# A change to a kernel

A Trainium2 kernel in raw Bass. Each change is traced through the code before it is run; then its result is given, and at the end why.

## The inputs

From the reference program:

~~~python
D_MODEL = 2048
BATCH = 1
SEQ = 256
DEPTH = 2
W_CONV = D_MODEL // 2
HEAD_DIM = 64
N_Q_HEADS = (D_MODEL // 2) // HEAD_DIM
N_KV_HEADS = N_Q_HEADS // 4
GQA_GROUP = N_Q_HEADS // N_KV_HEADS
W_ATT = N_Q_HEADS * HEAD_DIM
W_KV = N_KV_HEADS * HEAD_DIM
W_MIX = W_CONV + W_ATT
IN_SPLITS = [W_CONV, W_CONV, W_CONV, W_ATT, W_KV, W_KV, W_ATT]
W_IN = sum(IN_SPLITS)
CONV_WIDTH = 31
CONV_PAD = CONV_WIDTH // 2
WINDOW = 128
BLK = 128
NUM_BUCKETS = 32
MAX_DISTANCE = 128
PLE_DIM = 256
EPS = 1e-6
NEG = -1e30
DEPTH_2 = 1
D_MIX = D_MODEL
RWKV_HEAD = 64
RWKV_WIDTH = D_MIX // 2
RWKV_HEADS = RWKV_WIDTH // RWKV_HEAD
DECAY_LORA = 64
AAA_LORA = 64
GATE_LORA = 160
GN_EPS = 64e-5
QK_NOPE = 128
QK_ROPE = 64
V_HEAD = 128
MLA_WIDTH = D_MIX - RWKV_WIDTH
MLA_HEADS = MLA_WIDTH // V_HEAD
Q_LORA = 512
KV_LORA = 512
ROPE_THETA = 10000.0
Q_BLOCK = 128
D_FF = 5632
CONV_W = 3
NORM_EPS = 1e-6
NEG_INF = -1e30
D_IN = sum(IN_SPLITS_2)
_drawn_inputs = setup_inputs
def setup_inputs(seed=0):
    out = dict(first_inputs(seed))
    for name, value in second_inputs(seed + 1).items():
        if name != "x":
            out[name + "_2"] = value
    return out
def setup_inputs(seed=0):
    import zlib
    import numpy as np
    out = dict(_drawn_inputs(seed))
    spreads = {}
    factors = {'norm_g': 4.811,
     'conv_b': 3.686,
     'cln_g': 6.134,
     'cln_b': 7.198,
     'sink': 8.0,
     'pe_g': 3.612,
     'rwkv_w2_2': 32.399,
     'rwkv_k_k_2': 15.575,
     'rwkv_gn_w_2': 11.149,
     'rwkv_gn_b_2': 31.183,
     'mla_q_norm_g_2': 8.0,
     'mla_kv_norm_g_2': 5.586,
     'ffn_conv_b_2': 19.193,
     'rwkv_k_a_2': 3.38,
     'ffn_norm_g_2': 5.172}
    for name, (base, spread) in spreads.items():
        noise = np.random.default_rng([zlib.crc32(name.encode()), seed]).standard_normal(out[name].shape)
        drawn = base * np.exp(spread * noise) if base else spread * noise
        out[name] = jnp.asarray(drawn.astype(out[name].dtype))
    for name, factor in factors.items():
        out[name] = (out[name] * factor).astype(out[name].dtype)
    return out
~~~

## The kernel

This version passes the check below. Parts that the changes do not touch are left out, as marked.

~~~python
import numpy as np
from contextlib import ExitStack
import concourse.bass as bass
from concourse import mybir
F32 = mybir.dt.float32
F32R = mybir.dt.float32r
I32 = mybir.dt.int32
ALU = mybir.AluOpType
ACT = mybir.ActivationFunctionType
AX = mybir.AxisListType
P = 128
D = 2048
T = 256
KB = D // P
DEPTH = 2
HEADS, KV_HEADS, DH = 16, 4, 64
TAPS, PAD = 31, 15
# ... lines 18 to 20 left out
UNIT = 2048
# ... lines 22 to 24 left out
RING, LEAD = 4, 2
MLA_H, NOPE, ROPE, VH = 8, 128, 64, 128
FF_KB = 5632 // P
FF_CHUNKS = (32, 12)
RW_B = 8
CH = 32
NCH = T // CH
GN_EPS = 64e-5
# ... lines 33 to 37 left out
UNITS = []
# ... lines 39 to 45 left out
NU = len(UNITS)
COLS = {}
def _cols():
    at = 0
# ... lines 50 to 62 left out
        self.sem = ctx.enter_context(nc.semaphore(name))
# ... lines 64 to 66 left out
    def passed(self, n):
        self.base += n
    def ahead(self, n):
        now = Sig.__new__(Sig)
        now.sem, now.base = self.sem, self.base
        self.base += n
        return now
class Stage:
    def __init__(self):
        self.sp = self.act = self.v = self.pool = self.pe = lambda eng: None
    def sync(self, f):
        self.sp = f
    def scalar(self, f):
        self.act = f
    def vector(self, f):
        self.v = f
    def gpsimd(self, f):
        self.pool = f
    def tensor(self, f):
        self.pe = f
# ... lines 87 to 89 left out
    def start(self, eng):
        self.eng, self.n = eng, 0
        return self
    def end(self):
        self.sig.passed(self.n)
        self.n = 0
# ... lines 96 to 106 left out
def program(nc, xT, pT, weights, params, sinks, rel_bias, lora, positions, consts, onehot, band_mask, masks, inv_freq, table, chunk_mats, out):
    ctx = ExitStack()
    with ctx:
        word = 0
        def place(name, shape, dtype=F32, at=None):
            nonlocal word
            n = int(np.prod(shape[1:]))
            n = (n + 7) // 8 * 8
            if at is None:
                at, word = word, word + n
            assert 4 * (at + n) <= room, (name, at + n, room // 4)
            return nc.alloc_sbuf_tensor_at(name, list(shape), dtype, offset=base + 4 * at)
# ... lines 119 to 133 left out
        sq = place("sq", [P, T])
        t0 = place("t0", [P, T + 8])
        t1 = place("t1", [P, T + 8])
        t2 = place("t2", [P, T + 8])
# ... lines 138 to 142 left out
        area = word
        opnd = [place("opA", [P, KB, 2 * T], F32R), place("opB", [P, KB, 2 * T], F32R)]
        arena = word
        arena_n = room // 4 - arena
        ps = ctx.enter_context(nc.psum_tensor("ps", [P, 8, 512], F32))
        def par_of(name, l=0):
            at, n = COLS[name, l]
            return par[:, at:at + n]
# ... lines 151 to 154 left out
        hi_done, lo_done, mm_done, ev_done = sig("hi_done"), sig("lo_done"), sig("mm_done"), sig("ev_done")
        dve_chain, act_chain, pool_chain = Chain(sig("dve_step")), Chain(sig("act_step")), Chain(sig("pool_step"))
# ... lines 157 to 159 left out
        def load_unit(sp, u, x=None):
            r = u % RING
            sp.dma_start(raw[:, r, :], weights[u if x is None else x, :, :]).then_inc(raw_in[r].sem, 16)
        def spread(x, n, at=1):
# ... lines 164 to 167 left out
        def sp_unit(sp, u0, j, i=0):
            sp.wait_ge(mm_done.sem, 4 * i + (u0 + j + 1))
            load_unit(sp, u0 + j + RING, None if isinstance(i, int) and i == 0 else 4 * i + (u0 + j + RING))
        def act_split(act, u0, j, i=0):
            v = u0 + j + LEAD
            act.wait_ge(raw_in[v % RING].sem, 16 * i + 16 * (v // RING + 1))
            act.activation(whi[:, v % RING, :], raw[:, v % RING, :], ACT.Copy).then_inc(hi_done.sem, 1)
        def dve_split(v_, u0, j, i=0, width=UNIT):
            v = u0 + j + LEAD
            v_.wait_ge(hi_done.sem, 4 * i + (v + 1))
            v_.tensor_tensor(wlo(v % RING, 0, width), raw[:, v % RING, 0:width], whi[:, v % RING, 0:width].bitcast(F32),
                             ALU.subtract).then_inc(lo_done.sem, 1)
        def pool_split(pool, u0, j, i=0):
            v = u0 + j + LEAD
            pool.wait_ge(hi_done.sem, 4 * i + (v + 1))
            pool.tensor_tensor(wlo(v % RING), raw[:, v % RING, :], whi[:, v % RING, :].bitcast(F32),
                               ALU.subtract).then_inc(lo_done.sem, 1)
# ... lines 185 to 190 left out
        crossed = place("crossed", [P, 2, T], at=area + 2 * KB * 2 * T + 40 * T)
        def both_halves(pe, u, b, w0, op, k, start, stop):
            s = u % RING
            cross = ps[:, b, :], whi[:, s, w0:w0 + P], op[:, k, :]
            if not stop:
                pe.matmul(*cross, start=start, stop=False)
            mm = pe.matmul(ps[:, b, 0:T], wlo(s, w0, w0 + P), op[:, k, 0:T], start=False, stop=False)
# ... lines 198 to 206 stand in the diff
            if need == 1 or start:
                pe.wait_ge(ev_done.sem, 4 * i + (u + 2 - need))
            b = u % 2 if bank is None else bank
            for n, k in enumerate(order or range(kb)):
                if ready is not None:
                    pe.wait_ge(*ready(k0 + k + 1))
# ... lines 213 to 217 left out
        def units(eng, u0, n, body, chain=None, per=0, head=0):
# ... lines 219 to 236 left out
                def _(sp):
                    for stage in stages:
                        stage.sp(sp)
                @block.scalar
                def _(act):
                    for stage in stages:
                        stage.act(act)
                @block.vector
                def _(v):
                    for stage in stages:
                        stage.v(v)
                @block.gpsimd
                def _(pool):
                    for stage in stages:
                        stage.pool(pool)
                @block.tensor
                def _(pe):
                    for stage in stages:
                        stage.pe(pe)
# ... lines 256 to 276 left out
            def _(sp):
                sp.dma_start(par[:, :], params).then_inc(par_in.sem, 16)
                for q in range(4):
                    sp.dma_start(quarters(hT, q), xT[4 * q:4 * q + 4, :, :].rearrange("k p t -> p k t")).then_inc(x_in[q].sem, 16)
                    if q < 2:
                        load_unit(sp, q)
                for dst, src in ((ones[:, :], consts[1, :, :]), (ident[:, :], consts[0, :, :]), (head_ones[:, :], consts[2, :, :]),
                                 (sink_b[:, :], sinks.to_broadcast([P, DEPTH * HEADS])),
                                 (rb[:, :], rel_bias), (oh[:, :], onehot), (bm[:, :], band_mask.to_broadcast([HEADS, 512]))):
                    sp.dma_start(dst, src).then_inc(loaded.sem, 16)
                load_unit(sp, 2)
                load_unit(sp, 3)
# ... lines 289 to 323 left out
            def _(pool):
                pool.memset(small[:, 2:3], 0.0).then_inc(sq_done.sem, 1)
            @block.tensor
            def _(pe):
                pe.wait_ge(*loaded(112))
                pe.matmul(ps[0:HEADS, 2, :], rb[:, :], oh[:, :], start=True, stop=True).then_inc(table_mm.sem, 1)
# ... lines 330 to 333 left out
        def stat_pe(pe, stat, bank=7):
            pe.matmul(ps[:, bank, 0:T], ones[:, :], ssq[:, :], start=True, stop=True).then_inc(stat[0].sem, 1)
        def stat_dve(v, stat, bank=7):
# ... lines 337 to 377 left out
        ml, wi, ch, no = {}, {}, {}, {}
        def reuse_front_semaphores():
# ... lines 380 to 387 stand in the diff
        def phase_front(l, u0, op, nxt, ready=None, summed=None):
            conv_w = par_of("conv_w", l).rearrange("p (c k) -> p c k", k=TAPS + 1)
# ... lines 390 to 397 left out
            read = cross_read.ahead(36)
# ... lines 399 to 436 left out
                    act.activation(ps[:, 6, 0:T], src, ACT.Tanh, scale=0.5).then_inc(fr["gate"].sem, 1)
# ... lines 438 to 460 left out
                    act.activation(nxt[:, CB + h, 0:T], ps[:, 7, 0:T], ACT.Copy).then_inc(fr["hi"].sem, 1)
# ... lines 462 to 566 left out
                    v.scalar_tensor_tensor(dst, ps[:, 6, 0:T], 1.0, src, ALU.add, ALU.mult).then_inc(fr["gated"].sem, 1)
# ... lines 568 to 610 left out
                    v.tensor_tensor(dst, o, spread(s[:, 24:28].rearrange("p (e q) -> p e q", e=2), DH, 3), ALU.mult).then_inc(fr["normed"].sem, 1)
# ... lines 612 to 616 left out
                    v.scalar_tensor_tensor(ps[:, 7, 0:T], ps[:, 4, T:2 * T], 0.5, bz_s[:, h % 3, :], ALU.mult, ALU.mult).then_inc(fr["mixed"].sem, 1)
                def low_part(h):
                    v.wait_ge(*fr["hi"](h + 1))
                    v.tensor_tensor(nxt[:, CB + h, T:2 * T], ps[:, 7, 0:T], nxt[:, CB + h, 0:T].bitcast(F32), ALU.subtract).then_inc(fr["lo"].sem, 1)
# ... lines 621 to 660 left out
                        v.scalar_tensor_tensor(y_ln[:, :, :], spread(ps[:, 5, 0:T], CB), -1.0 / (CB * P), y_ln[:, :, :], ALU.mult, ALU.add).then_inc(fr["centred"].sem, 1)
                    if m == 39:
                        v.wait_ge(*fr["var_mm"](2))
                        v.tensor_scalar(t2[:, 0:T], ps[:, 5, T:2 * T], 1.0 / (CB * P), EPS, ALU.mult, ALU.add).then_inc(fr["var"].sem, 1)
# ... lines 665 to 697 left out
            def _(pool):
                pool.wait_ge(lo_done.sem, u0 + LEAD)
                units(pool, u0, 44, lambda j, i, m: pool_split(pool, u0, j, i))
# ... lines 701 to 806 left out
        def residual_step(v, link, c, add, nxt, gain, new, written, summed):
            if summed is not None:
                v.wait_ge(summed.sem, summed.base + c)
            v.tensor_tensor(t3[:, 0:T], hT[:, c, :], add, ALU.add).then_inc(new.sem, 1)
            v.wait_ge(new.sem, new.base + c + 1)
            if nxt is not None and gain is not None:
                link(v.tensor_scalar(nxt[:, c, 0:T], t3[:, 0:T], gain[:, c, :], None, ALU.mult))
                v.scalar_tensor_tensor(nxt[:, c, T:2 * T], t3[:, 0:T], gain[:, c, :], nxt[:, c, 0:T].bitcast(F32), ALU.mult, ALU.subtract).then_inc(written.sem, 1)
            elif nxt is not None:
                link(v.tensor_scalar(nxt[:, c, 0:T], t3[:, 0:T], 1.0, None, ALU.mult))
                v.tensor_tensor(nxt[:, c, T:2 * T], t3[:, 0:T], nxt[:, c, 0:T].bitcast(F32), ALU.subtract).then_inc(written.sem, 1)
            if nxt is None and gain is not None:
                link(v.tensor_scalar(hT[:, c, :], t3[:, 0:T], gain[:, c, :], None, ALU.mult))
# ... lines 820 to 826 stand in the diff
                stat = stat_here()
                e_squared, e_summed = e_sqd.ahead(KB), e_sumd.ahead(KB)
            if gain is not None:
                gain = gain.rearrange("p (c o) -> p c o", o=1)
            second_gain = par_of("final_g").rearrange("p (c o) -> p c o", o=1)
            last4 = u0 + n_units == NU
            new = h_new.ahead(KB)
            written = nx_done.ahead(KB) if nxt is not None else None
            squared, summed = (sq_new.ahead(KB), sq_done.ahead(KB)) if squares else (None, None)
            head = 4 if ready is not None else 0
            read = cross_read.ahead(KB) if wide else None
# ... lines 838 to 840 left out
            def _(sp):
                units(sp, u0, n_units - 4 * last4, lambda j, i, m: sp_unit(sp, u0, j, i))
# ... lines 843 to 852 stand in the diff
                        if isinstance(i, int) and m == 0:
                            act.wait_ge(ev_done.sem, u0 + 2)
                        act.wait_ge(mm_done.sem, 4 * i + (u0 + j + 1))
                        act.activation(t1[:, 0:T], ps[:, (u0 + j) % 2, 0:T], ACT.Tanh, scale=0.5).then_inc(ev_done.sem, 1)
                def square(j, i):
                    c = i * 4 + j
                    act.wait_ge(new.sem, new.base + 4 * i + j + 1)
                    act.wait_ge(summed.sem, summed.base + 4 * i + j)
                    if squares == 2:
                        act.activation(sq2[:, 0, :], t3[:, 0:T], ACT.Square)
                        act.activation(sq2[:, 1, :], t3[:, 0:T], ACT.Square, scale=second_gain[:, c, :]).then_inc(squared.sem, 1)
                    else:
                        act.activation(sq[:, :], t3[:, 0:T], ACT.Square).then_inc(squared.sem, 1)
                def e_square(j, i, m):
                    body(j, i, m)
                    for x in range(2):
                        n = 8 * i + 2 * j + x if not isinstance(i, int) else 2 * m + x
                        act.activation(e_sq[:, n, :], e_raw[:, n, :], ACT.Square, scale=2.0).then_inc(e_squared.sem, 1)
                if e_gain is not None:
                    act.wait_ge(*e_front["odd_read"](8))
# ... lines 873 to 883 left out
            def _(v):
                link = dve_chain.start(v)
                if squares == 2:
# ... lines 887 to 893 stand in the diff
                        if e_gain is not None and j >= 8:
                            for x in range(2):
# ... lines 896 to 898 left out
                        if gated:
                            v.wait_ge(ev_done.sem, 4 * i + (u + 3))
                            link(v.scalar_tensor_tensor(t2[:, 0:T], t1[:, 0:T], 1.0, e_raw[:, c, :], ALU.add, ALU.mult))
                            residual_step(v, link, c, t2[:, 0:T], nxt, gain, new, written, summed)
# ... lines 903 to 909 stand in the diff
                            v.wait_ge(mm_done.sem, 4 * i + (u + 1))
                            residual_step(v, link, c, ps[:, ((u + flip * per_block) // per_block) % 2, 0:T], nxt, gain, new, written, summed)
                            v.memset(small[:, 1:2], 0.0).then_inc(ev_done.sem, per_block)
                steps = (2 if nxt is not None else 1) + (1 if gated or wide else 0)
                if e_gain is not None:
                    units(v, u0, 8, body, link, steps * 4)
                    stat_dve(v, stat)
                    units(v, u0 + 8, 8, lambda j, i, m: body(j + 8, i, m + 8), link, steps * 4)
                else:
                    units(v, u0, n_units - 4 * last4, body, link, steps * 4 // per_block)
                    if last4:
                        for m in range(n_units - 4, n_units):
                            body(m, 0, m)
                link.end()
            @stage.gpsimd
            def _(pool):
# ... lines 926 to 939 left out
                def body(c, i):
                    pool.wait_ge(squared.sem, squared.base + c + 1)
                    pool.tensor_tensor(total, total, part, ALU.add).then_inc(summed.sem, 1)
                    pool.wait_ge(summed.sem, summed.base + c + 1)
# ... lines 944 to 947 left out
            def _(pe):
                def body(j, i, m):
# ... lines 950 to 955 stand in the diff
                    units(pe, u0, 8, body, head=4)
                    pe.wait_ge(*e_summed(KB))
                    stat_pe(pe, stat)
                    units(pe, u0 + 8, 8, lambda j, i, m: body(j + 8, i, m + 8))
                else:
                    units(pe, u0, n_units, body, head=head)
# ... lines 962 to 964 left out
        r_, k_, v_ = uS[:, 0:8, :], uS[:, 8:16, :], uS[:, 16:24, :]
        wa, g0, g1 = uS[:, 24, :], uS[:, 25, :], uS[:, 26, :]
# ... lines 967 to 970 left out
        kk = place("kk", [P, RW_B, T], at=area + 8 * T)
        bonus = place("bonus", [P, RW_B, T], at=area + 16 * T)
# ... lines 973 to 1074 left out
                    act.activation(k_inv[:, :], k_inv[:, :], ACT.Ln).then_inc(mx["ln"].sem, 1)
# ... lines 1076 to 1176 left out
            def _(pool):
                pool.wait_ge(lo_done.sem, last + 4)
                for m in range(3, UP_UNITS):
                    pool_split(pool, u0, IN2_UNITS + m - LEAD)
                    if m == 4:
                        for c in range(4):
                            pool.wait_ge(*mx["lat_hi"](5 + c))
                            pool.tensor_tensor(c_q[:, c, T:2 * T], latent[:, 4 + c, :], c_q[:, c, 0:T].bitcast(F32), ALU.subtract).then_inc(mx["lat_lo"].sem, 1)
                pool.wait_ge(*mx["sol_out"](16))
                pool.memset(lower[:, 0:16, :], 0.0)
# ... lines 1187 to 1252 left out
                    v.scalar_tensor_tensor(chunks, chunks, -1.0, e_pos[:, :, 0:CH], ALU.mult, ALU.mult).then_inc(mx["ready"].sem, 1)
# ... lines 1254 to 1402 left out
                    mm.then_inc(mx["sums"].sem, 1)
# ... lines 1404 to 1470 left out
        def head_sums(pe, src, half):
            for n in range(4 * half, 4 * half + 4):
                mm = pe.matmul(ps[:, 2 + n // 2, (n % 2) * T:(n % 2) * T + T], head_ones[:, :], src[:, n, :], start=True, stop=True)
            mm.then_inc(rw_p.sem, 1)
        sums = ps[:, 2:6, :].rearrange("p b (c t) -> p (b c) t", c=2)
        rw_a, rw_v, rw_p = sig("rwkv_a"), sig("rwkv_v"), sig("rwkv_p")
        smm = place("smm", [P, 2, 3, P], at=word_rows)
        pTm = place("pTm", [P, 2, 3, P], at=word_rows + 3 * T)
        y_mla = place("y_mla", [P, MLA_H, T], at=spare)
        def phase_mla():
            scale = (NOPE + ROPE) ** -0.5
            with nc.Block() as block:
                @block.gpsimd
                def _(pool):
                    pool.memset(lower[:, 16:32, :], 0.0).then_inc(mx["cleared"].sem, 1)
                @block.sync
                def _(sp):
                    sp.wait_ge(*mx["cleared"](1))
                    for c in range(4):
                        sp.dma_start(lower[32 * c:32 * c + 32, :, 32 * c:32 * c + 32],
                                     chunk_mats[32 * c:32 * c + 32, :, :].rearrange("i s t -> s i t")).then_inc(mx["sol_in"].sem, 16)
                    sp.wait_ge(*mx["sol_in"](64))
# ... lines 1493 to 1539 left out
                def _(v):
# ... lines 1541 to 1556 left out
                        v.tensor_scalar(smm[:, h % 2, 1:3, :], smm[:, h % 2, 1:3, :], s[:, 11:12], None, ALU.mult).then_inc(ml["normed"].sem, 1)
                    def store(h):
                        v.wait_ge(*ml["outT"](h + 1))
                        v.tensor_copy(y_mla[:, h, :], ps[:, 6 + h % 2, 0:T]).then_inc(ml["stored"].sem, 1)
# ... lines 1561 to 1574 left out
        stage0 = arena + 27 * T
        tokA = place("tokA", [P, 2, 2, P], at=stage0)
# ... lines 1577 to 1583 stand in the diff
                def _(pool):
                    for pair in range(RW_B):
                        factor = spread(pc[:, pair, :], CH, 2).rearrange("p (s c) t -> p s c t", s=2)
                        for x, src in enumerate((a_gate, k_)):
# ... lines 1588 to 1593 stand in the diff
                        pair, sc = items[n]
                        t = slice(sc * P, sc * P + P)
                        if n:
                            pe.wait_ge(*wi["tok_read"](n))
                        pe.wait_ge(*wi["ends"](pair + 1))
# ... lines 1599 to 1601 left out
                    def scores(n):
                        pair, sc = items[n]
# ... lines 1604 to 1672 left out
                def _(v):
# ... lines 1674 to 1680 left out
                    for n, (pair, sc) in enumerate(items):
# ... lines 1682 to 1686 left out
                        v.tensor_copy(kk[:, pair, t], ps[:, 5, 3 * P:4 * P]).then_inc(wi["ry_read"].sem, 1)
                        for half in range(2):
                            v.wait_ge(*wi["mn"](2 * n + half + 1))
                            for c in (2 * half, 2 * half + 1):
                                v.scalar_tensor_tensor(step_m[:, pair, sc, c, :], eye2[:, :], pc[:, pair, 4 * sc + c:4 * sc + c + 1], ps[:, 6 * half + c % 2, 0:DH],
                                                       ALU.mult, ALU.add)
                                ins = v.tensor_copy(held[:, c, :], ps[:, 6 * half + c % 2, DH:P])
                            ins.then_inc(wi["mn_read"].sem, 1)
                        v.wait_ge(*wi["mn_read"](2 * n + 2))
                        v.tensor_copy(step_n[:, pair, sc, :, :], held[:, :, :]).then_inc(wi["held"].sem, 1)
                        v.wait_ge(*wi["held"](n + 1))
            for n, s in wi.items():
                s.passed({"mn": 32, "mn_read": 32, "ends": RW_B}.get(n, 16))
        held = place("held", [P, 4, DH], at=word_rows)
# ... lines 1701 to 1820 stand in the diff
            ff_w = par_of("ff_w").rearrange("p (c k) -> p c k", k=3)
            ff_b = par_of("ff_b").rearrange("p (c o) -> p c o", o=1)
            n_units = 2 * blocks
            stat = stat_here() if ready is not None else None
            conv_done, tanh, written, read = ff_t.ahead(blocks), ff_a.ahead(blocks), hl_done.ahead(blocks), cross_read.ahead(n_units)
# ... lines 1826 to 1828 left out
            def _(sp):
                units(sp, u0, n_units, lambda j, i, m: sp_unit(sp, u0, j, i))
            @stage.scalar
            def _(act):
                def body(j, i, m):
                    act_split(act, u0, j, i)
                    if ready is not None and isinstance(i, int) and m == 0:
                        stat_act(act, stat)
                    act_cross(act, u0, j, i, (u0 + j) % 2, read)
                    if j % 2:
                        act.wait_ge(conv_done.sem, conv_done.base + 2 * i + j // 2 + 1)
                        act.activation(t2[:, 0:T], t1[:, 0:T], ACT.Tanh, scale=0.5).then_inc(tanh.sem, 1)
                units(act, u0, n_units, body, head=4)
# ... lines 1842 to 1870 left out
            def _(pe):
                def body(j, i, m):
                    first = isinstance(i, int) and m == 0
                    pe_unit(pe, u0, j, i, op, need=2 if first and ready is None else 1, ready=ready if first else None, wide=True)
                    if first and ready is not None:
                        pe.wait_ge(*summed(KB))
                        stat_pe(pe, stat)
                units(pe, u0, n_units, body, head=4)
# ... lines 1879 to 1883 left out
            def _(pe):
                pe.wait_ge(*summed(KB))
                stat_pe(pe, stat)
            @stage.scalar
            def _(act):
                stat_act(act, stat)
            @stage.vector
            def _(v):
                stat_dve(v, stat)
                for q in range(4):
                    v.tensor_tensor(quarters(hT, q), quarters(hT, q), spread(rs[:, :], 4), ALU.mult).then_inc(new.sem, 1)
            @stage.sync
            def _(sp):
                for q in range(4):
                    sp.wait_ge(*new(q + 1))
                    sp.dma_start(out[:, 4 * q:4 * q + 4, :], quarters(hT, q)).then_inc(stored.sem, 16)
                sp.wait_ge(*stored(64))
            return stage
        u = 0
        ready = summed = None
        stages = [prologue()]
        for l in range(DEPTH):
# ... lines 1906 to 1910 left out
            mixed = phase_residual(u, opnd[1 - cur], opnd[cur], e_gain=par_of("pe_g", l), e_front=front.fr, wide=True, ready=front.written,
                                   order=[8, 9, 10, 11, 12, 13, 14, 0, 1, 2, 3, 4, 5, 6, 7, 15])
            u += 16
            gated = phase_residual(u, opnd[cur], opnd[1 - cur], in2_gain if last else par_of("norm_g", l + 1), gated=True,
                                   squares=1 + last, ready=mixed.written)
            u += 16
            stages += [mixed, gated]
            ready, summed = gated.written, gated.summed
        together(*stages, phase_mix(u, opnd[1], ready, summed))
# ... lines 1920 to 1929 stand in the diff
        down = phase_residual(u, act_hl, None, per_block=2, ready=up.written, flip=1, wide=True)
        u += 2 * KB
        up2 = phase_ffn_up(u, FF_CHUNKS[1], FF_CHUNKS[0], opnd[0])
        u += 2 * FF_CHUNKS[1]
# ... lines 1934 to 1940 stand in the diff
    n = np.abs(rel)
    exact = half // 2
# ... lines 1943 to 1953 left out
    units = np.zeros((NU, P, UNIT), np.float32)
    at = 0
# ... lines 1956 to 1972 left out
    g1 = np.concatenate([hg[:, P:], np.zeros((D, 32), np.float32), kpe], axis=1)
# ... lines 1974 to 1985 left out
    gate, up, down = _tiles(x["ffn_w_gate_2"][0], KB), _tiles(x["ffn_w_up_2"][0], KB), x["ffn_w_down_2"][0]
# ... lines 1987 to 2013 left out
    lora = np.zeros((P, 3, 1024), np.float32)
# ... lines 2015 to 2022 left out
    half = ROPE // 2
# ... lines 2024 to 2060 left out
~~~

## The check

Each version is built for the chip and then run in the instruction-level simulator with its race detector on. The run must end, and the outputs must be finite and agree with the reference within bounds. A version can fail by a data race, a semaphore race, a deadlock, NaN or inf, wrong values, a read of memory that it has not written, or a refusal by the build. The simulator fills memory that was never written with NaN and refuses most reads of bytes that still belong to an earlier tile. The race detector takes semaphore waits and drains, with what follows from them, as order. Queue order serves between TensorE's matmuls and transposes, except in the row-tile case below; on another engine it does not order a compute instruction's write after an earlier compute instruction's read, whatever the distance. It also counts as data races, when nothing orders them, two engines on one PSUM bank and 32-partition quadrant, reads included; two matmuls from different row tiles of one tiling mode into one bank and quadrant; and two Pool instructions in which different Q7 cores both read or both write the same 16 partitions, the cores being counted from each operand's start partition. A wait on an engine's compute instruction covers its earlier compute instructions. Most reads of SBUF or PSUM bytes last written under another tensor's name are refused, padding included.

## Change 1, to the kernel above

~~~diff
--- before.py
+++ after.py
@@ -198,9 +198,9 @@
             if stop:
                 mm = pe.matmul(*cross, start=False, stop=True)
             return mm
-        def act_cross(act, u0, j, i, b, read):
+        def act_cross(act, u0, j, i, b, read, bank=None):
             act.wait_ge(mm_done.sem, 4 * i + (u0 + j + 1))
-            act.activation(crossed[:, b, :], ps[:, b, T:2 * T], ACT.Copy).then_inc(read.sem, 1)
+            act.activation(crossed[:, b, :], ps[:, b if bank is None else bank, T:2 * T], ACT.Copy).then_inc(read.sem, 1)
         def pe_unit(pe, u0, j, i, op, kb=KB, k0=0, start=True, stop=True, bank=None, need=1, ready=None, wide=False, order=None):
             u = u0 + j
             pe.wait_ge(lo_done.sem, 4 * i + (u + 1))
@@ -380,8 +380,8 @@
             over = iter(fr_sigs.values())
             for signals, names in ((ml, ("scores", "biased", "exps", "normed", "probsT", "probsT_read", "outT", "stored")),
                                    (wi, ("tok", "tok_read", "sc", "masked", "G", "G_read", "aq", "aq_read", "ry", "ry_read", "mn", "mn_read", "ends", "held")),
-                                   (ch, ("state", "next", "y", "y_read")),
-                                   (no, ("lora", "centred", "sq", "var", "ln", "rstd", "g", "gated", "hi", "mla"))):
+                                   (ch, ("state", "next", "y", "y_read", "mla_hi", "mla_lo", "g", "g_read", "shift")),
+                                   (no, ("lora", "centred", "sq", "var", "ln", "rstd", "gated", "hi", "lo"))):
                 for n in names:
                     signals[n] = next(over).ahead(0)
         bias_ins = [sig(f"bias_in{x}") for x in range(2)]
@@ -820,7 +820,7 @@
             else:
                 link(v.tensor_scalar(hT[:, c, :], t3[:, 0:T], 1.0, None, ALU.mult))
         nx_done = sig("nx_done")
-        def phase_residual(u0, op, nxt, gain=None, gated=False, per_block=1, kb=KB, e_gain=None, e_front=None, squares=0, ready=None, flip=0, wide=False, order=None):
+        def phase_residual(u0, op, nxt, gain=None, gated=False, per_block=1, kb=KB, e_gain=None, e_front=None, squares=0, ready=None, flip=0, wide=False, order=None, early=None):
             n_units = KB * per_block
             if e_gain is not None:
                 e_gain = e_gain.rearrange("p (c o) -> p c o", o=1)
@@ -843,10 +843,11 @@
             @stage.scalar
             def _(act):
                 def body(j, i, m):
-                    if not isinstance(i, int) or u0 + m + LEAD < NU:
+                    opened = early is not None and isinstance(i, int)
+                    if not isinstance(i, int) or LEAD * opened <= m < NU - LEAD - u0:
                         act_split(act, u0, j, i)
                     if wide and (j + 1) % per_block == 0:
-                        act_cross(act, u0, j, i, ((u0 + j) // per_block + flip) % 2, read)
+                        act_cross(act, u0, j, i, ((u0 + j) // per_block + flip) % 2, read, early[m] if opened else None)
                     if squares and (not isinstance(i, int) or m > 0):
                         square(j - 1, i)
                     if gated:
@@ -887,7 +888,8 @@
                     link(v.tensor_tensor(in2_gain[:, :], par_of("final_g"), par_of("attn_g"), ALU.mult))
                 def body(j, i, m):
                     u = u0 + j
-                    if not isinstance(i, int) or u0 + m + LEAD < NU:
+                    opened = early is not None and isinstance(i, int)
+                    if not isinstance(i, int) or LEAD * opened <= m < NU - LEAD - u0:
                         dve_split(v, u0, j, i)
                     if (j + 1) % per_block == 0:
                         c = i * (4 // per_block) + j // per_block if not isinstance(i, int) else m // per_block
@@ -903,7 +905,7 @@
                         elif wide:
                             x = (u // per_block + flip) % 2
                             v.wait_ge(read.sem, read.base + c + 1)
-                            link(v.tensor_tensor(t2[:, 0:T], ps[:, x, 0:T], crossed[:, x, :], ALU.add))
+                            link(v.tensor_tensor(t2[:, 0:T], ps[:, early[m] if opened else x, 0:T], crossed[:, x, :], ALU.add))
                             v.memset(small[:, 1:2], 0.0).then_inc(ev_done.sem, per_block)
                             residual_step(v, link, c, t2[:, 0:T], nxt, gain, new, written, summed)
                         else:
@@ -950,6 +952,9 @@
                     half = j % per_block
                     first, final = half == 0, half == per_block - 1
                     opening = isinstance(i, int) and m < per_block and ready is not None
+                    if early is not None and isinstance(i, int):
+                        pe_unit(pe, u0, j, i, op, kb=KB // 2, start=False, bank=early[m], need=0, ready=ready if opening else None, wide=True)
+                        return
                     pe_unit(pe, u0, j, i, op, kb=kb if per_block == 1 else KB, k0=half * KB, start=first, stop=final,
                             bank=((u0 + j) // per_block + flip) % 2, need=1 if flip and opening else per_block, ready=ready if opening else None, wide=wide, order=order if opening else None)
                 if e_gain is not None:
@@ -1577,7 +1582,7 @@
         tokV = place("tokV", [P, 2, P], at=stage0 + 512)
         aq = place("aq", [P, 2, 2, P], at=stage0 + 768)
         scm = place("scm", [P, 2, 2, 3, P], at=second + 24 * T)
-        def phase_within():
+        def phase_within(u_next):
             items = [(pair, sc) for pair in range(RW_B) for sc in range(2)]
             with nc.Block() as block:
                 @block.gpsimd
@@ -1588,6 +1593,8 @@
                             ins = pool.tensor_tensor(chunk_ends[:, pair, :, x, :].rearrange("p s (c t) -> p s c t", t=CH),
                                                      src[:, pair, :].rearrange("p (s c t) -> p s c t", s=2, t=CH), factor, ALU.mult)
                         ins.then_inc(wi["ends"].sem, 1)
+                    for j in range(LEAD):
+                        pool_split(pool, u_next - LEAD, j)
                 @block.tensor
                 def _(pe):
                     def transposed(n):
@@ -1701,120 +1708,161 @@
         step_m = place("step_m", [P, RW_B, 2, 4, DH], at=area + 24 * T)
         step_n = place("step_n", [P, RW_B, 2, 4, DH], at=second + 8 * T)
         state = place("state", [P, 2, RW_B, DH], at=stage0)
-        def phase_chain(u_next):
-            with nc.Block() as block:
-                @block.gpsimd
-                def _(pool):
-                    pool.wait_ge(*ch["state"](2))
-                    for j in range(LEAD):
-                        pool_split(pool, u_next - LEAD, j)
-                @block.tensor
-                def _(pe):
-                    for c in range(1, NCH):
-                        pe.wait_ge(*ch["state"](c))
-                        if c > 1:
-                            pe.wait_ge(*ch["y_read"](c - 1))
-                        for todo in ("next", "y"):
-                            if todo == "next" and c == NCH - 1:
-                                continue
-                            for pair in range(RW_B):
-                                for h in range(2):
-                                    r = slice(DH * h, DH * h + DH)
-                                    s = state[r, c % 2, pair, :]
-                                    if todo == "next":
-                                        mm = pe.matmul(ps[r, 2 + h, pair * DH:pair * DH + DH], step_m[r, pair, c // 4, c % 4, :], s, start=True, stop=True)
-                                    else:
-                                        mm = pe.matmul(ps[r, 4 + h, pair * CH:pair * CH + CH], s, r_[r, pair, c * CH:c * CH + CH], start=True, stop=True)
-                            mm.then_inc(ch[todo].sem, 1)
-                @block.vector
-                def _(v):
-                    v.tensor_copy(state[:, 1, :, :], step_n[:, :, 0, 0, :]).then_inc(ch["state"].sem, 1)
-                    for c in range(1, NCH):
-                        if c < NCH - 1:
-                            v.wait_ge(*ch["next"](c))
+        lora_g = place("lora_g", [P, 2, 1024], at=arena + 8 * T)
+        gate_w = place("gate_w", [P, RW_B, T], at=area)
+        early_bank = (6, 7, 0, 1)
+        def early_products(pe, u0, n, ks, op):
+            u = u0 + n
+            pe.wait_ge(lo_done.sem, u + 1)
+            for k in ks:
+                both_halves(pe, u, early_bank[n], k * P, op, k, k == ks[0] and k != 8 or n >= 2 and k == 8, False)
+        def phase_chain(u_next, op):
+            gn_w, gn_b = par_of("gn_w"), par_of("gn_b")
+            stage = Stage()
+            @stage.sync
+            def _(sp):
+                sp.dma_start(lora_g[:, :, :], lora[:, 1:3, :]).then_inc(no["lora"].sem, 16)
+            @stage.gpsimd
+            def _(pool):
+                pool.wait_ge(*ch["state"](1))
+                pool.wait_ge(*ch["mla_hi"](1))
+                pool.tensor_tensor(op[:, 12:16, T:2 * T], y_mla[:, 4:8, :], op[:, 12:16, 0:T].bitcast(F32), ALU.subtract).then_inc(ch["mla_lo"].sem, 1)
+                pool_split(pool, u_next, 0)
+                pool_split(pool, u_next, 1)
+                pool.wait_ge(*ch["mla_hi"](2))
+                pool.tensor_tensor(op[:, 8:12, T:2 * T], y_mla[:, 0:4, :], op[:, 8:12, 0:T].bitcast(F32), ALU.subtract).then_inc(ch["mla_lo"].sem, 1)
+            @stage.scalar
+            def _(act):
+                act.activation(op[:, 12:16, 0:T], y_mla[:, 4:8, :], ACT.Copy).then_inc(ch["mla_hi"].sem, 1)
+                act_split(act, u_next, 0)
+                act_split(act, u_next, 1)
+                for x in range(RW_B // 2):
+                    act.wait_ge(*ch["g"](x + 1))
+                    for n in (2 * x, 2 * x + 1):
+                        ins = act.activation(gate_w[:, n, :], ps[:, x % 2, (n % 2) * T:(n % 2) * T + T], ACT.Copy, scale=gn_w[:, n:n + 1])
+                    ins.then_inc(ch["g_read"].sem, 1)
+                act.wait_ge(*ch["state"](NCH - 1))
+                act.activation(op[:, 8:12, 0:T], y_mla[:, 0:4, :], ACT.Copy).then_inc(ch["mla_hi"].sem, 1)
+            @stage.tensor
+            def _(pe):
+                def gates(x):
+                    if x == 0:
+                        pe.wait_ge(*no["lora"](16))
+                    if x >= 2:
+                        pe.wait_ge(*ch["g_read"](x - 1))
+                        pe.wait_ge(*ch["shift"](x - 1))
+                    for n in (2 * x, 2 * x + 1):
+                        dst = ps[:, x % 2, (n % 2) * T:(n % 2) * T + T]
+                        pe.matmul(dst, lora_g[:, 0, n * P:n * P + P], g0, start=True, stop=False)
+                        mm = pe.matmul(dst, lora_g[0:32, 1, n * P:n * P + P], g1[0:32, :], start=False, stop=True)
+                    mm.then_inc(ch["g"].sem, 1)
+                for c in range(1, NCH):
+                    pe.wait_ge(*ch["state"](c))
+                    if c > 1:
+                        pe.wait_ge(*ch["y_read"](c - 1))
+                    for todo in ("next", "y"):
+                        if todo == "next" and c == NCH - 1:
+                            continue
+                        for pair in range(RW_B):
                             for h in range(2):
                                 r = slice(DH * h, DH * h + DH)
-                                ins = v.tensor_tensor(state[r, (c + 1) % 2, :, :], ps[r, 2 + h, :].rearrange("p (b d) -> p b d", b=RW_B),
-                                                      step_n[r, :, c // 4, c % 4, :], ALU.add)
-                            ins.then_inc(ch["state"].sem, 1)
-                        v.wait_ge(*ch["y"](c))
+                                s = state[r, c % 2, pair, :]
+                                if todo == "next":
+                                    mm = pe.matmul(ps[r, 2 + h, pair * DH:pair * DH + DH], step_m[r, pair, c // 4, c % 4, :], s, start=True, stop=True)
+                                else:
+                                    mm = pe.matmul(ps[r, 4 + h, pair * CH:pair * CH + CH], s, r_[r, pair, c * CH:c * CH + CH], start=True, stop=True)
+                        mm.then_inc(ch[todo].sem, 1)
+                    if c == 1:
+                        pe.wait_ge(*ch["mla_lo"](1))
+                    if c <= 2:
+                        early_products(pe, u_next, c - 1, range(12, 16), op)
+                    elif c <= 6:
+                        gates(c - 3)
+                    else:
+                        pe.wait_ge(*ch["mla_lo"](2))
+                        early_products(pe, u_next, 0, range(8, 12), op)
+            @stage.vector
+            def _(v):
+                v.tensor_copy(state[:, 1, :, :], step_n[:, :, 0, 0, :]).then_inc(ch["state"].sem, 1)
+                for c in range(1, NCH):
+                    if c < NCH - 1:
+                        v.wait_ge(*ch["next"](c))
                         for h in range(2):
                             r = slice(DH * h, DH * h + DH)
-                            dst = kk[r, :, c * CH:c * CH + CH]
-                            ins = v.tensor_tensor(dst, ps[r, 4 + h, 0:T].rearrange("p (b t) -> p b t", b=RW_B), dst, ALU.add)
-                        ins.then_inc(ch["y_read"].sem, 1)
-            for n, s in ch.items():
-                s.passed({"next": NCH - 2}.get(n, NCH - 1))
-        lora_g = place("lora_g", [P, 2, 1024], at=arena + 8 * T)
-        def phase_norm(op):
+                            ins = v.tensor_tensor(state[r, (c + 1) % 2, :, :], ps[r, 2 + h, :].rearrange("p (b d) -> p b d", b=RW_B),
+                                                  step_n[r, :, c // 4, c % 4, :], ALU.add)
+                        ins.then_inc(ch["state"].sem, 1)
+                    v.wait_ge(*ch["y"](c))
+                    for h in range(2):
+                        r = slice(DH * h, DH * h + DH)
+                        dst = kk[r, :, c * CH:c * CH + CH]
+                        ins = v.tensor_tensor(dst, ps[r, 4 + h, 0:T].rearrange("p (b t) -> p b t", b=RW_B), dst, ALU.add)
+                    ins.then_inc(ch["y_read"].sem, 1)
+                    if c >= 4:
+                        x = c - 4
+                        v.wait_ge(*ch["g_read"](x + 1))
+                        for n in (2 * x, 2 * x + 1):
+                            ins = v.scalar_tensor_tensor(bonus[:, n, :], bonus[:, n, :], gn_b[:, n:n + 1], ps[:, x % 2, (n % 2) * T:(n % 2) * T + T], ALU.add, ALU.mult)
+                        ins.then_inc(ch["shift"].sem, 1)
+            return stage
+        def phase_norm(u_next, op):
             y, sq_, rstd = kk, uS[:, 0:8, :], uS[:, 16:24, :]
-            gn_w, gn_b = par_of("gn_w"), par_of("gn_b")
+            stage = Stage()
+            stage.written = lambda n: no["lo"]((n + 3) // 4)
             def half(x, h):
                 return x[:, 4 * h:4 * h + 4, :]
-            with nc.Block() as block:
-                @block.sync
-                def _(sp):
-                    sp.dma_start(lora_g[:, :, :], lora[:, 1:3, :]).then_inc(no["lora"].sem, 16)
-                @block.tensor
-                def _(pe):
-                    for h in range(2):
-                        head_sums(pe, y, h)
-                    for h in range(2):
-                        pe.wait_ge(*no["sq"](h + 1))
-                        head_sums(pe, sq_, h)
-                    pe.wait_ge(*no["lora"](16))
-                    for n in range(RW_B):
-                        dst = ps[:, (6, 7, 0, 1)[n // 2], (n % 2) * T:(n % 2) * T + T]
-                        pe.matmul(dst, lora_g[:, 0, n * P:n * P + P], g0, start=True, stop=False)
-                        mm = pe.matmul(dst, lora_g[0:32, 1, n * P:n * P + P], g1[0:32, :], start=False, stop=True)
-                        if n % 4 == 3:
-                            mm.then_inc(no["g"].sem, 1)
-                @block.scalar
-                def _(act):
-                    act.activation(op[:, 8:16, 0:T], y_mla[:, :, :], ACT.Copy).then_inc(no["mla"].sem, 1)
-                    for h in range(2):
-                        act.wait_ge(*no["centred"](h + 1))
-                        act.activation(half(sq_, h), half(y, h), ACT.Square).then_inc(no["sq"].sem, 1)
-                    for h in range(2):
-                        act.wait_ge(*no["var"](h + 1))
-                        act.activation(half(rstd, h), half(rstd, h), ACT.Ln).then_inc(no["ln"].sem, 1)
-                    for h in range(2):
-                        act.wait_ge(*no["ln"](h + 1))
-                        act.activation(half(rstd, h), half(rstd, h), ACT.Exp, scale=-0.5).then_inc(no["rstd"].sem, 1)
-                    for h in range(2):
-                        act.wait_ge(*no["gated"](h + 1))
-                        act.activation(half(op, h)[:, :, 0:T], half(y, h), ACT.Copy).then_inc(no["hi"].sem, 1)
-                @block.gpsimd
-                def _(pool):
-                    pool.wait_ge(*no["mla"](1))
-                    pool.tensor_tensor(op[:, 8:16, T:2 * T], y_mla[:, :, :], op[:, 8:16, 0:T].bitcast(F32), ALU.subtract)
-                @block.vector
-                def _(v):
-                    link = dve_chain.start(v)
-                    for h in range(2):
-                        v.wait_ge(*rw_p(h + 1))
-                        v.scalar_tensor_tensor(half(y, h), half(sums, h), -1.0 / DH, half(y, h), ALU.mult, ALU.add).then_inc(no["centred"].sem, 1)
-                    for h in range(2):
-                        v.wait_ge(*rw_p(h + 3))
-                        v.tensor_scalar(half(rstd, h), half(sums, h), 1.0 / DH, GN_EPS, ALU.mult, ALU.add).then_inc(no["var"].sem, 1)
-                    for h in range(2):
-                        v.wait_ge(*no["rstd"](h + 1))
-                        for n in range(4 * h, 4 * h + 4):
-                            ins = v.scalar_tensor_tensor(y[:, n, :], y[:, n, :], gn_w[:, n:n + 1], rstd[:, n, :], ALU.mult, ALU.mult)
-                        link(ins)
-                        for n in range(4 * h, 4 * h + 4):
-                            ins = v.scalar_tensor_tensor(y[:, n, :], y[:, n, :], gn_b[:, n:n + 1], bonus[:, n, :], ALU.add, ALU.add)
-                        link(ins)
-                        v.wait_ge(*no["g"](h + 1))
-                        gate = ps[:, (6, 0)[h]:(8, 2)[h], :].rearrange("p b (c t) -> p (b c) t", c=2)
-                        v.tensor_tensor(half(y, h), half(y, h), gate, ALU.mult).then_inc(no["gated"].sem, 1)
-                    for h in range(2):
-                        v.wait_ge(*no["hi"](h + 1))
-                        v.tensor_tensor(half(op, h)[:, :, T:2 * T], half(y, h), half(op, h)[:, :, 0:T].bitcast(F32), ALU.subtract)
-                    link.end()
-            rw_p.passed(4)
-            for n, s in no.items():
-                s.passed({"lora": 16, "mla": 1}.get(n, 2))
+            @stage.tensor
+            def _(pe):
+                pe.wait_ge(*ch["y_read"](NCH - 1))
+                for h in range(2):
+                    head_sums(pe, y, h)
+                early_products(pe, u_next, 1, range(8, 12), op)
+                for h in range(2):
+                    pe.wait_ge(*no["sq"](h + 1))
+                    head_sums(pe, sq_, h)
+                for n in (2, 3):
+                    pe.wait_ge(*ch["g_read"](n + 1))
+                    pe.wait_ge(*ch["shift"](n + 1))
+                    early_products(pe, u_next, n, range(8, 16), op)
+            @stage.scalar
+            def _(act):
+                for h in range(2):
+                    act.wait_ge(*no["centred"](h + 1))
+                    act.activation(half(sq_, h), half(y, h), ACT.Square).then_inc(no["sq"].sem, 1)
+                for h in range(2):
+                    act.wait_ge(*no["var"](h + 1))
+                    act.activation(half(rstd, h), half(rstd, h), ACT.Ln).then_inc(no["ln"].sem, 1)
+                for h in range(2):
+                    act.wait_ge(*no["ln"](h + 1))
+                    act.activation(half(rstd, h), half(rstd, h), ACT.Exp, scale=-0.5).then_inc(no["rstd"].sem, 1)
+                for h in range(2):
+                    act.wait_ge(*no["gated"](h + 1))
+                    act.activation(half(op, h)[:, :, 0:T], half(gate_w, h), ACT.Copy).then_inc(no["hi"].sem, 1)
+            @stage.vector
+            def _(v):
+                link = dve_chain.start(v)
+                for h in range(2):
+                    v.wait_ge(*rw_p(h + 1))
+                    v.scalar_tensor_tensor(half(y, h), half(sums, h), -1.0 / DH, half(y, h), ALU.mult, ALU.add).then_inc(no["centred"].sem, 1)
+                for h in range(2):
+                    v.wait_ge(*rw_p(h + 3))
+                    v.tensor_scalar(half(rstd, h), half(sums, h), 1.0 / DH, GN_EPS, ALU.mult, ALU.add).then_inc(no["var"].sem, 1)
+                v.wait_ge(*ch["g_read"](RW_B // 2))
+                v.wait_ge(*no["centred"](2))
+                for h in range(2):
+                    link(v.tensor_tensor(half(gate_w, h), half(y, h), half(gate_w, h), ALU.mult))
+                def low_half(h):
+                    v.wait_ge(*no["hi"](h + 1))
+                    v.tensor_tensor(half(op, h)[:, :, T:2 * T], half(gate_w, h), half(op, h)[:, :, 0:T].bitcast(F32), ALU.subtract).then_inc(no["lo"].sem, 1)
+                for h in range(2):
+                    v.wait_ge(*no["rstd"](h + 1))
+                    link(v.tensor_tensor(half(gate_w, h), half(gate_w, h), half(rstd, h), ALU.mult))
+                    if h == 1:
+                        low_half(0)
+                    v.tensor_tensor(half(gate_w, h), half(gate_w, h), half(bonus, h), ALU.add).then_inc(no["gated"].sem, 1)
+                low_half(1)
+                link.end()
+            return stage
         act_hl = place("act_hl", [P, FF_CHUNKS[0], 2 * T], F32R, at=second)
         ff_t, ff_a, hl_done = sig("ff_conv"), sig("ff_tanh"), sig("hl_done")
         def phase_ffn_up(u0, blocks, c0, op, ready=None, summed=None):
@@ -1920,10 +1968,9 @@
         reuse_front_semaphores()
         u += IN2_UNITS + UP_UNITS
         phase_mla()
-        phase_within()
-        phase_chain(u)
-        phase_norm(opnd[1])
-        mixed = phase_residual(u, opnd[1], opnd[0], par_of("ffn_g"), squares=1, wide=True)
+        phase_within(u)
+        chain, normed = phase_chain(u, opnd[1]), phase_norm(u, opnd[1])
+        mixed = phase_residual(u, opnd[1], opnd[0], par_of("ffn_g"), squares=1, wide=True, ready=normed.written, early=early_bank)
         u += 16
         up = phase_ffn_up(u, FF_CHUNKS[0], 0, opnd[0], mixed.written, mixed.summed)
         u += 2 * FF_CHUNKS[0]
@@ -1934,7 +1981,7 @@
         down2 = phase_residual(u, act_hl, None, par_of("final_g2"), kb=FF_CHUNKS[1], squares=1, ready=up2.written)
         u += KB
         assert u == NU
-        together(mixed, up, down, up2, down2, phase_out(down2.summed))
+        together(chain, normed, mixed, up, down, up2, down2, phase_out(down2.summed))
 def _buckets():
     rel = np.arange(512) - 255
     half = BUCKETS // 2
~~~

### Trace

1. The diff, in order.
 - `act_cross` gains `bank`, the PSUM bank read into `crossed[:, b]`.
 - `reuse_front_semaphores`: `ch` grows from 4 to 9 names, `no` shrinks from 10 to 9.
 - `phase_residual` gains `early`. ACT, DVE and PE take banks `early[m]` when `i` is an int; ACT and DVE skip splits for m = 0, 1; PE does only k = 0..7 with `need=0`.
 - `phase_within`: Pool splits units u and u+1.
 - `phase_chain` becomes a Stage. It adds the lora DMA, MLA hi/lo, two ACT and two Pool splits, gates in banks 0/1, `gate_w` at `area`, the bonus shift, and early products.
 - `phase_norm` becomes a Stage using `gate_w`, `lo`, and banks 2..7, 0, 1.
 - The calls and `together` are changed; `mixed` gets `ready` and `early`.

2. Semaphore names. The old total is 8+14+4+10 = 36; the new total is 8+14+9+9 = 40. `next(over)` needs 40 entries in `fr_sigs`, whose definition is left out. No shortage can be shown.

3. Early start flags, `k == ks[0] and k != 8 or n >= 2 and k == 8`. For n = 0 and 1, ks 12..15 starts at 12, and the later call with 8..11 has start False. For n = 2 and 3, ks 8..15 starts at 8. Then `pe_unit(..., start=False, bank=early[m], need=0)` adds k = 0..7. No other matmul in chain or norm writes banks 6 and 7, and `mixed` has neither `e_gain` nor `gated`, so bank 7 gets no statistic. The sums remain open correctly, which agrees with the `has_written` rules of the Trainium skill's page "PSUM — Partial Sum Buffer".

4. Banks 0/1 for gates. x = 0..3 is issued at c = 3..6 in banks 0, 1, 0, 1. `gates(2)` waits `g_read(1)` and `shift(1)`, and the shift comes from DVE at c = 4, before PE's c = 5 needs it. `gates(3)` waits `shift(2)`, made at DVE c = 5. The last shift is made at c = 7 after `g_read(4)`, from gates issued at PE c = 6. There is no cycle. DVE reads a bank only after `g_read(x + 1)`, so ACT and DVE do not collide. Early units 2 and 3 wait counts 3 and 4 of both signals, the last users of banks 0 and 1.

5. Chain state. `state` counts 1 at the start, then c = 1..6 gives 7 = NCH-1. ACT writes `op[:, 8:12]` only after `state(7)`, so if `step_n` aliases that half of `opnd[1]`, its last read is covered. At c = 7 PE waits `mla_lo(2)`; ACT reaches it after gates x = 3, issued at c = 6. No deadlock.

6. Norm. `head_sums` on y waits `y_read(7)`. DVE reads `bonus`, its own write at the last shift, after waiting `centred(2)`, a later DVE instruction. That covers the write, so the same-engine hazard closes. `low_half` waits `hi(h+1)`, which follows `gated(h+1)`. `written(n)` gives lo 1 for n = 1..4 and 2 for n = 5..8, matching the halves that k = 0..7 reads.

7. Aliases. `lora_g` lies over the k_ part of the arena if `uS` starts there; `k_` is last read in within, behind its block's end. `gate_w` takes `area`..+8T, below `kk`. Its previous tenant is unprinted. When `mixed` writes `nxt[:, 0]` over `gate_w`, PE's unit has already waited both `lo` counts, and DVE waits `read`, which ACT raises after `mm_done`. That closes the reuse.

8. Parity. Units 0..3 use banks 6, 7, 0, 1 and unit 4 uses u%2. The later `down` pairs units by `(u0 + j) // 2` starting 80 units on, so u is even. Unit 4 takes bank 0 after the wait `ev_done(u+1)`, which is the evacuation of unit 2. Bank 1 behaves likewise for unit 5.

9. Who is opened? The test is `opened = early is not None and isinstance(i, int)`. PE is called with `head=head`, and head is 4 now that `ready` is given. The up stage likewise passes `head=4` wherever a body tests `isinstance(i, int) and m == 0`. The DVE call is unchanged: `units(v, u0, n_units - 4 * last4, body, link, steps * 4 // per_block)`, with `head=0` by default in `def units(eng, u0, n, body, chain=None, per=0, head=0)`. For `mixed`, `last4` is false, so the explicit static tail is absent too. The body of `units` is left out. By its printed signature and uses, DVE's trips carry a loop register, and `opened` is False on DVE.

10. Consequence on DVE, first trip (j = 0). `if not isinstance(i, int) or ...` is true, so `dve_split` of unit u+2 runs. It waits only `hi_done(u+3)`, long satisfied by the chain's `act_split(act, u_next, 0)`. It writes `wlo((u+2) % 4)`, already written by `pool_split(pool, u_next, 0)` and read by PE in `early_products(pe, u_next, 2, ...)`. Is that read ordered before the DVE write? DVE's last PE wait in norm is `rw_p(4)`, raised before those products. The lo/hi waits reach ACT and DVE only. Nothing orders the two, so the write races the matmul read.

11. The same trip next reads `ps[:, x, 0:T]` with x = u%2 = 0 instead of bank 6, after `read`. ACT's `read` covers unit u's matmuls. Unit u+2's final products go into bank 0 at `early[2]`, with `need=0` and so no evacuation wait. That is an unordered PE write against a DVE read in one bank and quadrant. The page "PSUM — Partial Sum Buffer" calls such a pair a collision. `lo_done` also advances two too far, and the values would be wrong as well.

12. Could ACT have the same problem? Its `units` call is unprinted. Its `square(j - 1, i)` guard `m > 0` implies that a static first trip exists there, so ACT is probably opened. That argument does not extend to DVE, whose old body needed static trips only for the `last4` tail.

13. Weighing. The banks, gate waits, norm and alias handovers close where printed. The fault met first is DVE's second split of unit u+2 against PE's early reads, followed by the bank 0 read against PE. It rests on `units` peeling nothing at `head=0`, as the signature suggests. If `units` peels by itself, the version most likely passes, with the write of `nxt` over `gate_w` as the riskiest access, closed by `stage.written`. The forecast is a data race, held with moderate confidence.

Verdict before the run: it fails with a data race (chance of passing: 46 in 100).

### Result

The version failed with a data race.

~~~text
RaceCondition: Single-core race (core 0)
WRITE(low_50) without proper synchronization with prior op READ(low_50) which is PE instruction #9387, but this WRITE is only synchronized with PE instructions through #9385.
Prior Instruction I-18625 :  PE Matmult out=[dt.float32@ps_set:[[4096, 128], [1, 256]]] in=[dt.float32r@opB_70_set+4096:[[8192, 128], [1, 256]], dt.float32r@low_50_set+1024:[[8192, 128], [1, 128]]] start_tensor_calc=False stop_tensor_calc=False tile_size=(128, 128) tile_position=(0, 0) 
Current Instruction I-17296 : DVE TensorTensor wait:S[hi_done]>=R[DVE_tmp_17293] out=[dt.float32r@low_50_set:[[8192, 128], [1, 2048]]] in=[dt.float32@raw_49_set:[[8192, 128], [1, 2048]], dt.float32@whi_51_set:[[8192, 128], [1, 2048]]] op=AluOpType.subtract  update:S[lo_done]++1
~~~

## Trying a fix

Steps 9 and 10 found this fault. The register wait `S[hi_done]>=R[DVE_tmp_17293]` shows DVE unpeeled, so `dve_split` repeats unit u+2. Its write of `low_50` meets PE #9387, the `k = 8` read at `low_50_set+1024` into bank 0; waits reach only #9385. DVE must peel four units.

~~~diff
--- before.py
+++ after.py
@@ -919,5 +919,8 @@
                     units(v, u0 + 8, 8, lambda j, i, m: body(j + 8, i, m + 8), link, steps * 4)
                 else:
-                    units(v, u0, n_units - 4 * last4, body, link, steps * 4 // per_block)
+                    peeled = 0 if early is None else len(early)
+                    for m in range(peeled):
+                        body(m, 0, m)
+                    units(v, u0 + peeled, n_units - 4 * last4 - peeled, lambda j, i, m: body(j + peeled, i, m + peeled), link, steps * 4 // per_block)
                     if last4:
                         for m in range(n_units - 4, n_units):
~~~

Four static bodies make `opened` true on DVE: units 0 and 1 skip the split, and the sums are read from banks 6, 7, 0, 1. The other twelve units use the offset form printed for `e_gain`. ACT's reuse of `crossed` is covered by `square` waiting `new`. The remaining risks are ACT's unprinted `units` call, which likely peels four, and the chain's count across static steps and loop, though the final static tail and the `squares == 2` link suggest it holds. Chance of passing: 83 in 100.

The patched version passed the check.

The run confirms that four static trips on DVE cure the fault, that the chain's count holds across them and the loop, and that ACT's left-out `units` call, a guess in the forecast, needed no change; it was not run on a chip. The patch adds no wait and gives up no part of the change, only four DVE bodies written out ahead of the loop. No other printed call needs the same repair.

## Why change 1 failed

The check's rule decides: a DVE write after a PE read needs order from semaphore waits or drains, and here neither gives it. Before the change, unit u+2 had one split, DVE's own, and PE waited for `lo_done` before reading it; no product of that unit came earlier.

A chip would be harmed too (not run): DVE would add bank 0 instead of bank 6, with PE's remaining products for u+2 going there unordered, a bank collision if the two meet.

The trace in hindsight. Steps 9 and 10 decided it.

Step 1 is false in "banks 2..7, 0, 1": norm touches 2 to 5, 7, 0 and 1, while bank 6 belongs to chain's n = 0.

Steps 9 and 12 rested on the left-out body of `units` and ACT's left-out call. The register in the message settles DVE, and the patched version, which touches only DVE, settles ACT as already peeled. That the kernel builds and passes settles step 2's forty names. Step 11's bank 0 fault is absent from the patched version, because DVE reads `early[m]` there.

To carry over. When a loop body takes a special path only on statically peeled trips, compare the peel count in each engine's `units` call. An engine that peels no trips, neither through `head` nor by bodies written out by hand, runs the ordinary path, with its extra split and its ordinary bank, against the others' early one.
